# A change to a kernel

A Trainium2 kernel in raw Bass. Each change is traced through the code before it is run; then its result is given, and at the end why.

## The inputs

From the reference program:

~~~python
D_MODEL = 1024
BATCH = 1
SEQ = 1024
DEPTH = 1
N_MEM = 256
RET_HEADS = 4
RET_DV = D_MODEL // 2 // RET_HEADS
RET_DK = RET_DV // 2
RET_QK_W = RET_HEADS * RET_DK
RET_V_W = RET_HEADS * RET_DV
DIFF_HEADS = 4
DIFF_DH = D_MODEL // 2 // DIFF_HEADS // 2
DIFF_DV = 2 * DIFF_DH
DIFF_QK_W = DIFF_HEADS * 2 * DIFF_DH
DIFF_V_W = DIFF_HEADS * DIFF_DV
MIX_W = RET_V_W + DIFF_V_W
IN_COLS = 2 * RET_QK_W + 2 * RET_V_W + 2 * DIFF_QK_W + DIFF_V_W
XATTN_HEADS = 4
XATTN_DH = D_MODEL // XATTN_HEADS
D_FF = ((8 * D_MODEL // 3 + 127) // 128) * 128
RET_CHUNK = 128
Q_BLOCK = 128
ROPE_BASE = 10000.0
EPS = 1e-6
CHUNK = 64
N_MIXERS = 2
N_POOL_LAYERS = (DEPTH + N_MIXERS - 1) // N_MIXERS
N_GLA_LAYERS = DEPTH // N_MIXERS
POOL_WIDTH = D_MODEL
POOL_WINDOWS = (2, 4, 8, 16)
POOL_GROUPS = len(POOL_WINDOWS)
POOL_GROUP_DIM = POOL_WIDTH // POOL_GROUPS
GLA_HEADS = 4
GLA_KEY_WIDTH = D_MODEL // 2
GLA_VALUE_WIDTH = D_MODEL
GLA_HEAD_K = GLA_KEY_WIDTH // GLA_HEADS
def setup_inputs(seed=0):
    out = dict(first_inputs(seed))
    for name, value in second_inputs(seed + 1).items():
        if name != "x":
            out[name + "_2"] = value
    return out
def setup_inputs(seed=0):
    import zlib
    import numpy as np
    out = dict(_drawn_inputs(seed))
    spreads = {}
    factors = {'ffn1_norm': 4.518,
     'ret_out_norm': 7.858,
     'diff_lq1': 7.277,
     'diff_lk1': 8.0,
     'diff_out_norm': 5.625,
     'xattn_norm': 8.0,
     'mem_norm': 8.0,
     'ffn2_norm': 7.998,
     'norm_w_2': 4.281,
     'pool_group_b_2': 5.313,
     'final_norm_w_2': 7.99,
     'diff_lq2': 8.0,
     'diff_lk2': 8.0}
    for name, (base, spread) in spreads.items():
        noise = np.random.default_rng([zlib.crc32(name.encode()), seed]).standard_normal(out[name].shape)
        drawn = base * np.exp(spread * noise) if base else spread * noise
        out[name] = __import__('jax').numpy.asarray(drawn.astype(out[name].dtype))
    for name, factor in factors.items():
        out[name] = (out[name] * factor).astype(out[name].dtype)
    return out
~~~

## The kernel

This version passes the check below. Parts that the changes do not touch are left out, as marked.

~~~python
from contextlib import ExitStack
import numpy as np
import concourse.bass as bass
from concourse import mybir
ALU = mybir.AluOpType
ACT = mybir.ActivationFunctionType
AX = mybir.AxisListType
F32 = mybir.dt.float32
F32R = mybir.dt.float32r
P = 128
S = 1024
D = 1024
KT = D // P
TT = S // P
# ... lines 15 to 19 left out
H = 4
EPS = 1e-6
LAMBDA_INIT = 0.2
DIFF_SCALE = 0.125
# ... lines 24 to 52 left out
def plan():
    at, n, u = {}, 0, 0
# ... lines 55 to 68 left out
        at[name] = (n, u)
# ... lines 70 to 73 left out
def build(nc, a, consts, rot, spill, out):
    at = plan()
# ... lines 76 to 79 left out
    with ExitStack() as ctx:
        sem = lambda name: ctx.enter_context(nc.semaphore(name))
# ... lines 82 to 86 left out
        def over(name, shape, dt, offset):
            return nc.alloc_sbuf_tensor_at(name, shape, dt, offset=offset)
        K1 = 1024
# ... lines 90 to 93 left out
        a_r1 = base[0]
# ... lines 95 to 101 left out
        acc, rstd, acc2, rfin = here("acc", [P, S]), here("rstd", [P, S]), here("acc2", [P, S]), here("rfin", [P, S])
# ... lines 103 to 105 left out
        ident_r, mask_r = here("ident_r", [P, P], F32R), here("mask_r", [P, P], F32R)
        lamv = here("lamv", [P, 2])
        small = here("small", [P, 64])
        assert base[0] <= nc.sbuf_usable_end, (base[0], nc.sbuf_usable_end)
        ident, ones = cst[:, C_ID:C_ID + P], cst[:, C_ONES:C_ONES + P]
# ... lines 111 to 114 left out
        pb = over("pb", [P, 8, S], F32, a_xt)
        pa_f, pb_f = pa[:].rearrange("p t n -> p (t n)"), pb[:].rearrange("p t n -> p (t n)")
        y = over("y", [P, 8, S], F32, a_r0)
        y_f = y[:].rearrange("p t n -> p (t n)")
        w0 = a_r0 + 32 * K1
        rott = over("rott", [P, 2, S], F32, a_acc)
        qk = over("qk", [P, 4, P], F32, w0 + 8 * K1)
        qkh, qkl = over("qkh", [P, 4, P], F32R, w0 + 10 * K1), over("qkl", [P, 4, P], F32R, w0 + 12 * K1)
        vc = over("vc", [P, 4, P], F32, w0 + 14 * K1)
        rvh, rvl = over("rvh", [P, 4, P], F32R, w0 + 16 * K1), over("rvl", [P, 4, P], F32R, w0 + 18 * K1)
        kz = over("kz", [P, 2, P], F32, w0 + 20 * K1)
        kzh, kzl = over("kzh", [P, 2, P], F32R, w0 + 21 * K1), over("kzl", [P, 2, P], F32R, w0 + 22 * K1)
        inh, inl = over("inh", [P, 4, P], F32R, w0 + 23 * K1), over("inl", [P, 4, P], F32R, w0 + 25 * K1)
        rs = over("rs", [P, 2, P], F32, w0 + 27 * K1)
        rsh, rsl = over("rsh", [P, 2, P], F32R, w0 + 28 * K1), over("rsl", [P, 2, P], F32R, w0 + 29 * K1)
        rtmp_a = over("rtmp_a", [P, 2, 2, P], F32, w0 + 30 * K1)
        rtmp = [rtmp_a[:, 0], rtmp_a[:, 1]] + [T3[:, c:c + 2 * P].rearrange("p (c n) -> p c n", c=2) for c in (4 * P, 6 * P)]
        inf = T1[:, 0:512].rearrange("p (h n) -> p h n", h=4)
# ... lines 133 to 140 stand in the diff
        vf = over("vf", [P, KT, M], F32, a_acc + 8 * K1)
        memr = over("memr", [P, MT, D], F32, a_acc + 8 * K1)
        qsh, qsl = (over(nm, [P, 2, KT, P], F32R, w0 + 16 * K1 + 8 * K1 * i) for i, nm in enumerate(("qsh", "qsl")))
        pxh, pxl = (over(nm, [P, 2, KT, P], F32R, a_r0 + 8 * K1 * i) for i, nm in enumerate(("pxh", "pxl")))
        ex = (T1, T2)
        outrow = (T1, T2)
        fgain, frow = acc, acc2
        ps = ctx.enter_context(nc.psum_tensor("ps", [P, 4, S], F32))
        bank = lambda b: ps[:, b // 2, (b % 2) * 512:(b % 2) * 512 + 512]
        s_cst, s_vec, s_lrow, s_x, s_rot, s_mem, s_frow = map(sem, ("s_cst", "s_vec", "s_lrow", "s_x", "s_rot", "s_mem", "s_frow"))
        s_raw = [sem("s_raw0"), sem("s_raw1")]
        s_whi, s_wlo = sem("s_whi"), sem("s_wlo")
        s_mm, s_evac = sem("s_mm"), sem("s_evac")
        s_setup_act, s_setup_dve, s_lam = sem("s_setup_act"), sem("s_setup_dve"), sem("s_lam")
        s_sqrt, s_rstd, s_sq2, s_acc2 = map(sem, ("s_sqrt", "s_rstd", "s_sq2", "s_acc2"))
        s_ahi, s_alo, s_sq, s_acc = sem("s_ahi"), sem("s_alo"), sem("s_sq"), sem("s_acc")
        s_silu, s_h, s_hhi, s_hlo = sem("s_silu"), sem("s_h"), sem("s_hhi"), sem("s_hlo")
        s_spill, s_reload = sem("s_spill"), sem("s_reload")
        s_dve, s_pool = sem("s_dve"), sem("s_pool")
        s_out = [sem("s_out0"), sem("s_out1")]
        (s_sg, s_rotd, s_qkh, s_qkl, s_vtr, s_ktr, s_vh, s_vl, s_kz, s_kzh, s_kzl, s_inner, s_inf, s_inh,
         s_inl, s_kv, s_r, s_rh, s_rl, s_o, s_rsq, s_rms, s_rroot, s_on, s_ytr, s_y) = map(sem, (
             "s_sg", "s_rotd", "s_qkh", "s_qkl", "s_vtr", "s_ktr", "s_vh", "s_vl", "s_kz", "s_kzh", "s_kzl",
             "s_inner", "s_inf", "s_inh", "s_inl", "s_kv", "s_r", "s_rh", "s_rl", "s_o", "s_rsq", "s_rms",
             "s_rroot", "s_on", "s_ytr", "s_y"))
        (s_dqh, s_dql, s_vt, s_dvtr, s_dvh, s_dvl, s_s, s_nm, s_exp, s_a, s_t, s_pth, s_ptl, s_pv, s_dsq,
# ... lines 167 to 172 stand in the diff
         s_xe, s_xn, s_xt, s_xph, s_xpl, s_xpv, s_xy, s_xyl, s_qc) = map(sem, (
             "s_msq", "s_mms", "s_mroot", "s_mn", "s_mhi", "s_mlo", "s_khi", "s_klo", "s_vf", "s_vxh", "s_vxl",
             "s_qh", "s_ql", "s_xs", "s_xnm", "s_xe", "s_xn", "s_xt", "s_xph", "s_xpl", "s_xpv", "s_xy", "s_xyl", "s_qc"))
        s_pd, s_phi, s_plo, s_psilu, s_pq, s_yy, s_fsq, s_fms, s_froot, s_fo = map(sem, (
            "s_pd", "s_phi", "s_plo", "s_psilu", "s_pq", "s_yy", "s_fsq", "s_fms", "s_froot", "s_fo"))
        def weights(name):
            return a[name].rearrange("l (k p) n -> p (l k) n", p=P)
        def landed(u):
            rotary = max(0, min(2, (u - U["win"]) // 2 + 1))
            return 16 * (u // 2 + 1 + (H - 1) * rotary)
        block = ctx.enter_context(nc.Block())
        @block.sync
        def _(sp):
            sp.dma_start(cst[:], consts).then_inc(s_cst, 16)
            xv = a["x"].rearrange("b (t p) d -> p (b t) d", p=P)
            for t in range(0, TT, 2):
                sp.dma_start(xin[:, t:t + 2], xv[:, t:t + 2]).then_inc(s_x, 16)
            vectors = (("ffn1_norm", G_FFN1), ("mix_norm", G_MIX), ("xattn_norm", G_X), ("mem_norm", G_MEM),
                       ("ffn2_norm", G_FFN2), ("norm_w_2", G_NORM2), ("pool_scale_2", G_PS))
            for name, row in vectors:
                sp.dma_start(grow[row:row + KT, :], a[name].rearrange("l (k p) -> (l k) p", p=P)).then_inc(s_vec, 16)
            sp.dma_start(grow[G_FIN:G_FIN + KT, :], a["final_norm"].rearrange("(k p) -> k p", p=P)).then_inc(s_vec, 16)
            sp.dma_start(grow[G_PB:G_PB + KT, :], a["pool_group_b_2"].rearrange("l g (k p) -> (l g k) p", p=P)).then_inc(s_vec, 16)
            sp.dma_start(grow[G_RET:G_RET + H, :], a["ret_out_norm"].rearrange("l h p -> (l h) p")).then_inc(s_vec, 16)
            sp.dma_start(grow[G_DIFF:G_DIFF + H, :], a["diff_out_norm"].rearrange("l h p -> (l h) p")).then_inc(s_vec, 16)
            for i, name in enumerate(("diff_lq1", "diff_lk1", "diff_lq2", "diff_lk2")):
                sp.dma_start(lrow[0:1, i, :], a[name]).then_inc(s_lrow, 16)
            def load(u, j, src, kn=KT, first=False):
                if not first:
                    sp.wait_ge(s_wlo, u - 1)
                sp.dma_start(raw[:, j, 0:kn], src).then_inc(s_raw[j], 16)
            def ffn(f, first):
                wg, wu = weights(f + "_w_gate"), weights(f + "_w_up")
                wd = weights(f + "_w_down")
                for c, (t0, k) in enumerate(CHUNKS):
# ... lines 208 to 217 left out
                    with sp.Fori(0, 2) as i:
                        for j in range(4):
                            load(u + 4 * i + j, j % 2, wd[:, t0:t0 + k, bass.ds(i * (4 * P) + j * P, P)], k)
            def project(u, w, count, col0=0):
                with sp.Fori(0, count // 4) as i:
                    for j in range(4):
                        load(u + 4 * i + j, j % 2, w[:, :, bass.ds(i * (4 * P) + (col0 + j * P), P)])
            ffn("ffn1", True)
            win = weights("w_in")
            for j in range(4):
                sp.wait_ge(s_wlo, U["win"] + j - 1)
                for h in range(H):
                    col = (j // 2) * 256 + 64 * h + 32 * (j % 2)
                    sp.dma_start(raw[:, j % 2, :, 32 * h:32 * h + 32], win[:, :, col:col + 32]).then_inc(s_raw[j % 2], 16)
            sp.wait_ge(s_acc, R_FFN1 + KT)
            sp.dma_start(spill, xt[:]).then_inc(s_spill, 16)
            project(U["win"] + 4, win, 20, 4 * P)
            def project_units(name, w, js):
                for j in js:
                    load(U[name] + j, j % 2, w[:, :, j * P:(j + 1) * P])
# ... lines 238 to 245 stand in the diff
            project(U["wkv"], weights("xattn_wkv"), 2 * KT)
            project(U["wo"], weights("xattn_wo"), KT)
            ffn("ffn2", False)
            win2 = weights("pool_in_w_2")
            project(U["pool_u"], win2, KT)
            wg2 = a["pool_group_w_2"].rearrange("l g (k p) n -> p (l g) k n", p=P)
            for g in range(4):
# ... lines 253 to 257 left out
                if g == 0:
                    sp.wait_ge(s_mm, N["pool_stat"] + 2)
                    sp.dma_start(frow[0:1, :], a["final_norm_w_2"].rearrange("(o d) -> o d", o=1)).then_inc(s_frow, 16)
            project(U["pool_out"], weights("pool_out_w_2"), KT)
            for t in range(TT):
                sp.wait_ge(s_evac, N["final"] + t + 1)
                sp.dma_start(out[0, t * P:(t + 1) * P, :], outrow[t % 2]).then_inc(s_out[t % 2], 16)
            for j in range(2):
                sp.wait_ge(s_out[j], 16 * TT // 2)
        @block.tensor
        def _(pe):
# ... lines 269 to 272 left out
            def product(out_ap, pairs, first=True, last=True):
                for i, (lhs, rhs) in enumerate(pairs):
                    mm = pe.matmul(out_ap, lhs, rhs, start=first and i == 0, stop=last and i == len(pairs) - 1,
                                   skip_group_check=True)
                return mm
            def unit(n, u, j, slot, rh, rl, kts=range(KT), cols=S, ready=None):
                slot_free(n)
                pe.wait_ge(s_wlo, u + 1)
                for i, k in enumerate(kts):
                    if ready:
                        pe.wait_ge(ready[0], ready[1] + i + 1)
                    for p, (w, x) in enumerate(((w_hi, rh), (w_hi, rl), (w_lo, rh))):
                        for c0, c1 in HALVES:
                            if c0 >= cols:
                                continue
                            c1 = min(c1, cols)
# ... lines 289 to 329 left out
            def retention_scores(i, first):
# ... lines 331 to 342 left out
                for h in range(H):
                    rows = slice(32 * h, 32 * h + 32)
# ... lines 345 to 351 left out
            def retention_output(i, first):
# ... lines 353 to 364 left out
                for h in range(H):
                    rows = slice(32 * h, 32 * h + 32)
# ... lines 367 to 376 left out
            def retention_turn(i, first):
# ... lines 378 to 380 left out
                for h in range(H):
                    mm = pe.transpose(bank(7)[:, h * P:(h + 1) * P], on[:, h], ident)
# ... lines 383 to 388 left out
                retention_output(i, False)
                retention_scores(i + 1, False)
                retention_turn(i, False)
            retention_output(TT - 1, False)
# ... lines 393 to 455 stand in the diff
            pe.wait_ge(s_mn, 1)
            for q in range(2):
                n = N["memt"] + q
                slot_free(n)
                for k in range(4):
                    for t in range(MT):
                        c = k * M + t * P
                        mm = pe.transpose(ps[:, n % 4, c:c + P], memr[:, t, (4 * q + k) * P:(4 * q + k + 1) * P], ident)
# ... lines 464 to 466 left out
            for t in range(MT):
# ... lines 468 to 470 left out
                for k in range(KT):
                    mm = pe.transpose(ps[:, n % 4, k * P:(k + 1) * P], vf[:, k, t * P:(t + 1) * P], ident)
# ... lines 473 to 540 left out
        def _(act):
# ... lines 542 to 565 left out
            def ffn(f, hh, pairs0, residual):
# ... lines 567 to 569 left out
                for c, (t0, k) in enumerate(CHUNKS):
                    n0, u0 = N[f"{f}_up{c}"], U[f"{f}_up{c}"]
                    with act.Fori(0, k // 2) as i:
                        for q in range(2):
# ... lines 574 to 579 left out
                            act.activation(hh_f[:, bass.ds(i * (2 * S) + q * S, S)], T1, ACT.Copy).then_inc(s_hhi, 1)
# ... lines 581 to 592 left out
            act.activation(mask_r[:], cst[:, C_MASK:C_MASK + P], ACT.Copy).then_inc(s_setup_act, 1)
            act.wait_ge(s_dve, 2)
            act.activation(small[0:1, 2:4], small[0:1, 0:2], ACT.Exp).then_inc(s_setup_act, 1)
            for m in range(KT):
                split_residual(N["xt"] + m, R_XT, m, r0h, gain[:, G_FFN1:G_FFN1 + KT])
            for u in range(2):
                act.wait_ge(s_raw[u], 16)
                act.activation(w_hi[:, u], raw[:, u], ACT.Copy).then_inc(s_whi, 1)
# ... lines 601 to 609 left out
            def retention_split(i, first):
# ... lines 611 to 613 left out
                act.activation(qkh[:], qk[:], ACT.Copy).then_inc(s_qkh, 1)
                act.wait_ge(s_vtr, i + 1)
                act.activation(rvh[:], bank(4).rearrange("p (h n) -> p h n", h=4), ACT.Copy).then_inc(s_vh, 1)
                act.wait_ge(s_kz, i + 1)
                act.activation(kzh[:], kz[:], ACT.Copy).then_inc(s_kzh, 1)
            def retention_scores(i):
                act.wait_ge(s_inf, i + 1)
                act.activation(inh[:], inf, ACT.Copy).then_inc(s_inh, 1)
            def retention_norm(i):
                act.wait_ge(s_o, i + 1)
                act.activation(rsq, bank(6).rearrange("p (h n) -> p h n", h=4), ACT.Square).then_inc(s_rsq, 1)
# ... lines 625 to 627 left out
            def retention_state(i):
                act.wait_ge(s_r, i + 1)
                act.activation(rsh[:], rs[:], ACT.Copy).then_inc(s_rh, 1)
# ... lines 631 to 637 left out
            retention_scores(0)
            retention_step(0)
            with act.Fori(1, TT - 1) as i:
                retention_step(i)
            retention_norm(TT - 1)
# ... lines 643 to 662 stand in the diff
                else:
                    q, k = pa_f[:, bass.ds(i * S + 12 * S, S)], pb_f[:, bass.ds(i * S, S)]
                    act.wait_ge(s_s, 16 * i)
# ... lines 666 to 695 stand in the diff
                act.activation((T3, T2)[t], memr[:, t], ACT.Square, accum_out=small[:, t:t + 1]).then_inc(s_msq, 1)
            act.wait_ge(s_mms, 1)
            act.activation(small[:, 4:6], small[:, 2:4], ACT.Sqrt).then_inc(s_mroot, 1)
            for m in range(KT):
                step(N["wout"] + m, U["wout"] + m, m % 2)
# ... lines 701 to 703 left out
            with act.Fori(0, 2) as i:
                for j in range(4):
# ... lines 706 to 708 left out
                    act.activation(r1h_f[:, bass.ds(i * (4 * S) + j * S, S)], T1, ACT.Copy).then_inc(s_qh, 1)
            for q in range(2):
                n = N["memt"] + q
                act.wait_ge(s_mm, n + 1)
                for k in range(4):
                    act.activation(memh[:, 4 * q + k], ps[:, n % 4, k * M:(k + 1) * M], ACT.Copy,
                                   scale=gain[:, G_MEM + 4 * q + k:G_MEM + 4 * q + k + 1]).then_inc(s_mhi, 1)
            for m in range(2 * KT):
                n = N["wkv"] + m
                step(n, U["wkv"] + m, m % 2)
                if m < KT:
                    act.activation(kxh[:, m], ps[:, n % 4, 0:M], ACT.Copy).then_inc(s_khi, 1)
            for t in range(MT):
                n = N["vt"] + t
                act.wait_ge(s_mm, n + 1)
                act.activation(vxh[:, t], ps[:, n % 4], ACT.Copy).then_inc(s_vxh, 1)
            def xexp(i, par, first):
# ... lines 726 to 728 left out
                for h in range(H):
                    ins = act.activation(ex[par][:, h * M:(h + 1) * M], ps[:, 3 * par, h * M:(h + 1) * M], ACT.Exp, scale=XATTN_SCALE,
                                         bias=small[:, 16 + h:17 + h], accum_out=small[:, 20 + h:21 + h])
                ins.then_inc(s_xe, 1)
            def xweights(i, par, first):
# ... lines 734 to 736 left out
                act.activation(pxh[:, par].rearrange("p k n -> p (k n)"), ps[:, 1], ACT.Copy).then_inc(s_xph, 1)
            def xout(i, at):
                act.wait_ge(s_xpv, i + 1)
                act.activation(r1h[:, :, at], ps[:, 2].rearrange("p (k n) -> p k n", k=KT), ACT.Copy).then_inc(s_xy, 1)
# ... lines 741 to 765 left out
            for t in range(KT):
                step(N["pool_u"] + t, U["pool_u"] + t, t % 2)
                act.wait_ge(s_pd, t + 1)
                act.activation(r1h[:, t], (T3, T2)[t // 2 % 2], ACT.Copy).then_inc(s_phi, 1)
# ... lines 770 to 789 left out
        def _(dve):
# ... lines 791 to 831 left out
            def ffn(f, hh, hl, pairs0, split):
# ... lines 833 to 836 left out
                for c, (t0, k) in enumerate(CHUNKS):
                    n0, u0 = N[f"{f}_up{c}"], U[f"{f}_up{c}"]
                    with dve.Fori(0, k // 2) as i:
                        for q in range(2):
# ... lines 841 to 848 left out
                            at_t = bass.ds(i * (2 * S) + q * S, S)
# ... lines 850 to 890 left out
            for u in range(2):
                dve.wait_ge(s_whi, u + 1)
                dve.tensor_tensor(w_lo[:, u], raw[:, u], w_hi[:, u].bitcast(F32), ALU.subtract).then_inc(s_wlo, 1)
# ... lines 894 to 905 left out
            def retention_split(i):
                dve.wait_ge(s_qkh, i + 1)
                dve.tensor_tensor(qkl[:], qk[:], qkh[:].bitcast(F32), ALU.subtract).then_inc(s_qkl, 1)
                dve.wait_ge(s_ktr, i + 1)
                dve.tensor_tensor(kz[:], bank(5)[:, 0:2 * P].rearrange("p (c n) -> p c n", c=2), zeta, ALU.mult).then_inc(s_kz, 1)
                dve.wait_ge(s_vh, i + 1)
                dve.tensor_tensor(rvl[:], bank(4).rearrange("p (h n) -> p h n", h=4), rvh[:].bitcast(F32), ALU.subtract).then_inc(s_vl, 1)
                dve.wait_ge(s_kzh, i + 1)
                dve.tensor_tensor(kzl[:], kz[:], kzh[:].bitcast(F32), ALU.subtract).then_inc(s_kzl, 1)
            def retention_scores(i):
                dve.wait_ge(s_inner, i + 1)
                scores = ps[:, 0].rearrange("p (b h n) -> p h b n", b=2, h=4)[:, 0:2]
# ... lines 918 to 920 left out
                dve.tensor_tensor(inl[:], inf, inh[:].bitcast(F32), ALU.subtract).then_inc(s_inl, 1)
            def retention_state(i, first):
                dve.wait_ge(s_kv, i + 1)
                for c in range(2):
                    for h in range(H):
                        rows, kv = slice(32 * h, 32 * h + 32), bank(2 + c)[32 * h:32 * h + 32, h * P:(h + 1) * P]
# ... lines 927 to 932 left out
            def split_state(i):
                dve.wait_ge(s_rh, i + 1)
                dve.tensor_tensor(rsl[:], rs[:], rsh[:].bitcast(F32), ALU.subtract).then_inc(s_rl, 1)
            def mean_squares(i):
                dve.wait_ge(s_rsq, i + 1)
                dve.tensor_reduce(small[:, 12:16], rsq, AX.X, ALU.add).then_inc(s_ra, 1)
# ... lines 939 to 941 left out
                dve.tensor_scalar(small[:, 4:8], small[:, 56:60], EPS, None, ALU.add).then_inc(s_rms, 1)
# ... lines 943 to 950 left out
            def retention_gate(i, at):
                dve.wait_ge(s_ytr, i + 1)
                dve.tensor_tensor(y[:, 0:4, at], bank(7).rearrange("p (h n) -> p h n", h=4), pa[:, 8:12, at], ALU.mult).then_inc(s_y, 1)
            def retention_step(i, at, first):
# ... lines 955 to 960 left out
                retention_gate(i, at)
            dve.wait_ge(s_sg, 1)
            retention_split(0)
            retention_scores(0)
            retention_step(0, slice(0, P), True)
            with dve.Fori(1, TT - 1) as i:
                retention_step(i, bass.ds(i * P, P), False)
# ... lines 968 to 1010 stand in the diff
                dve.wait_ge(s_dqh, 2 * i + 1)
# ... lines 1012 to 1040 stand in the diff
                    dve.scalar_tensor_tensor(out=xl[:, k], in0=src[:, k], scalar=1.0 if g is None else g[:, k:k + 1],
                                             in1=xh[:, k].bitcast(F32), op0=ALU.mult, op1=ALU.subtract).then_inc(s_ylo, 1)
            split_output(0, y, r1h, r1l, ygain)
            dve.wait_ge(s_msq, MT)
            dve.tensor_scalar(small[:, 2:4], small[:, 0:2], 1.0 / D, EPS, ALU.mult, ALU.add).then_inc(s_mms, 1)
# ... lines 1046 to 1057 left out
            with dve.Fori(0, 2) as i:
                for j in range(4):
# ... lines 1060 to 1063 left out
                    dve.tensor_tensor(r1l_f[:, at_q], T1, r1h_f[:, at_q].bitcast(F32), ALU.subtract).then_inc(s_ql, 1)
# ... lines 1065 to 1073 left out
            for m in range(2 * KT):
                n = N["wkv"] + m
                step(n, U["wkv"] + m, m % 2)
                if m < KT:
                    dve.wait_ge(s_khi, m + 1)
                    dve.tensor_tensor(kxl[:, m], ps[:, n % 4, 0:M], kxh[:, m].bitcast(F32), ALU.subtract).then_inc(s_evac, 1)
                else:
                    dve.tensor_copy(vf[:, m - KT], ps[:, n % 4, 0:M]).then_inc(s_evac, 1)
            for t in range(MT):
                dve.wait_ge(s_vxh, t + 1)
                dve.tensor_tensor(vxl[:, t], ps[:, (N["vt"] + t) % 4], vxh[:, t].bitcast(F32), ALU.subtract).then_inc(s_evac, 1)
            def xmax(i, par):
                dve.wait_ge(s_xs, i + 1)
                dve.tensor_reduce(small[:, 52:56], ps[:, 3 * par].rearrange("p (h n) -> p h n", h=H), AX.X, ALU.max).then_inc(s_xa, 1)
                dve.wait_ge(s_xa, 2 * i + 1)
                dve.tensor_scalar(small[:, 16:20], small[:, 52:56], -XATTN_SCALE, None, ALU.mult).then_inc(s_xnm, 1)
            def xnorm(i, par):
# ... lines 1091 to 1094 left out
                dve.tensor_tensor(v, v, small[:, 48:52].unsqueeze(2).to_broadcast([P, H, M]), ALU.mult).then_inc(s_xn, 1)
            def xweights(i, par):
                dve.wait_ge(s_xph, i + 1)
                dve.tensor_tensor(pxl[:, par].rearrange("p k n -> p (k n)"), ps[:, 1],
                                  pxh[:, par].rearrange("p k n -> p (k n)").bitcast(F32), ALU.subtract).then_inc(s_xpl, 1)
            def xout(i, at):
                dve.wait_ge(s_xy, i + 1)
                dve.tensor_tensor(r1l[:, :, at], ps[:, 2].rearrange("p (k n) -> p k n", k=KT), r1h[:, :, at].bitcast(F32),
                                  ALU.subtract).then_inc(s_xyl, 1)
# ... lines 1104 to 1243 left out
~~~

## The check

Each version is built for the chip and then run in the instruction-level simulator with its race detector on. The run must end, and the outputs must be finite and agree with the reference within bounds. A version can fail by a data race, a semaphore race, a deadlock, NaN or inf, wrong values, a read of memory that it has not written, or a refusal by the build. The simulator fills memory that was never written with NaN and refuses most reads of bytes that still belong to an earlier tile.

## Change 1, to the kernel above

~~~diff
--- before.py
+++ after.py
@@ -133,8 +133,9 @@
         rsq = T2[:, 0:512].rearrange("p (h n) -> p h n", h=4)
         on = T3[:, 0:512].rearrange("p (h n) -> p h n", h=4)
         dqh, dql, dkh, dkl = (over(nm, [P, S], F32R, w0 + 4 * K1 * i) for i, nm in enumerate(("dqh", "dql", "dkh", "dkl")))
-        dvh, dvl = (over(nm, [P, TT, P], F32R, w0 + 4 * K1 * (4 + i)) for i, nm in enumerate(("dvh", "dvl")))
-        pth, ptl = (over(nm, [P, 2, TT, P], F32R, a_r1 + 8 * K1 * i) for i, nm in enumerate(("pth", "ptl")))
+        dv = over("dv", [P, TT, 2, P], F32R, w0 + 16 * K1)
+        pth, ptl = (over(nm, [P, 4, TT, P], F32R, a_r1 + 16 * K1 * i) for i, nm in enumerate(("pth", "ptl")))
+        turned, raw_out = acc2, rfin
         e = ((T1, T2), (acc[:], rstd[:]))
         memh, meml, kxh, kxl = (over(nm, [P, KT, M], F32R, a_r0 + 8 * K1 * i) for i, nm in enumerate(("memh", "meml", "kxh", "kxl")))
         vxh, vxl = (over(nm, [P, MT, D], F32R, w0 + 8 * K1 * i) for i, nm in enumerate(("vxh", "vxl")))
@@ -167,6 +168,7 @@
          s_dms, s_droot, s_don, s_dytr, s_dy) = map(sem, (
              "s_dqh", "s_dql", "s_vt", "s_dvtr", "s_dvh", "s_dvl", "s_s", "s_nm", "s_exp", "s_a", "s_t",
              "s_pth", "s_ptl", "s_pv", "s_dsq", "s_dms", "s_droot", "s_don", "s_dytr", "s_dy"))
+        s_oc, s_oadd = sem("s_oc"), sem("s_oadd")
         s_rtile, s_itile, s_ms2, s_ra, s_mx, s_da, s_dn, s_xa = map(sem, ("s_rtile", "s_itile", "s_ms2", "s_ra", "s_mx", "s_da", "s_dn", "s_xa"))
         s_yhi, s_ylo = sem("s_yhi"), sem("s_ylo")
         (s_msq, s_mms, s_mroot, s_mn, s_mhi, s_mlo, s_khi, s_klo, s_vf, s_vxh, s_vxl, s_qh, s_ql, s_xs, s_xnm,
@@ -238,8 +240,9 @@
             project_units("wout", weights("w_out"), (0, 1))
             sp.wait_ge(s_evac, N["win"] + 24)
             sp.dma_start(rott[:], rot).then_inc(s_rot, 16)
-            sp.wait_ge(s_dy, H)
+            sp.wait_ge(s_dql, H)
             sp.dma_start(xt[:], spill).then_inc(s_reload, 16)
+            sp.wait_ge(s_dy, 2 * H)
             sp.dma_start(memr[:], a["mem"].rearrange("b (t p) d -> p (b t) d", p=P)).then_inc(s_mem, 16)
             project_units("wout", weights("w_out"), range(2, KT))
             project(U["wq"], weights("xattn_wq"), KT)
@@ -393,63 +396,81 @@
             retention_turn(TT - 1, False)
             pe.wait_ge(s_y, TT)
             pe.sem_inc(s_t, 2)
-            def scores(i, t):
+            def scores(i, t, c):
                 g = 8 * i + t
                 w = (t + 1) * P
-                if t == 0:
-                    pe.wait_ge(s_dql, i + 1)
-                for c in range(2):
-                    rows = slice(64 * c, 64 * c + 64)
-                    pe.wait_ge(s_exp, 2 * g + c + 1)
-                    for c0 in range(0, w, 512):
-                        c1 = min(c0 + 512, w)
-                        product(ps[:, c, c0:c1], [(qq[rows, t * P:w], kk[rows, c0:c1])
-                                                  for qq, kk in ((dqh, dkh), (dqh, dkl), (dql, dkh))], last=False)
-                    mm = pe.matmul(ps[:, c, t * P:w], ident_r[:], mask_r[:], start=False, stop=True, skip_group_check=True)
-                    mm.then_inc(s_s, 1)
-            def turn_output(i):
-                pe.wait_ge(s_don, i + 1)
-                for t in range(TT):
-                    mm = pe.transpose(ps[:, 3, t * P:(t + 1) * P], rfin[:, t * P:(t + 1) * P], ident)
-                mm.then_inc(s_dytr, 1)
+                rows = slice(64 * c, 64 * c + 64)
+                pe.wait_ge(s_exp, 2 * g + c + 1)
+                for c0 in range(0, w, 512):
+                    c1 = min(c0 + 512, w)
+                    product(ps[:, c, c0:c1], [(qq[rows, t * P:w], kk[rows, c0:c1])
+                                              for qq, kk in ((dqh, dkh), (dqh, dkl), (dql, dkh))], last=False)
+                mm = pe.matmul(ps[:, c, t * P:w], ident_r[:], mask_r[:], start=False, stop=True, skip_group_check=True)
+                mm.then_inc(s_s, 1)
             def weighted_values(g, t):
                 pe.wait_ge(s_ptl, g + 1)
+                pe.wait_ge(s_oadd, g + 1)
+                o = 256 * (t % 2)
                 for b in range(t + 1):
-                    mm = product(ps[:, 3, t * P:(t + 1) * P], [(pp[:, t % 2, b], vv[:, b]) for pp, vv in (
-                        (pth, dvh), (pth, dvl), (ptl, dvh))], first=(b == 0), last=(b == t))
+                    pe.matmul(bank(6)[:, o:o + 256], pth[:, t % 4, b], dv[:, b].rearrange("p c n -> p (c n)"), start=(b == 0),
+                              stop=False, skip_group_check=True)
+                    mm = pe.matmul(bank(6)[:, o:o + P], ptl[:, t % 4, b], dv[:, b, 0], start=False, stop=(b == t),
+                                   skip_group_check=True)
                 mm.then_inc(s_pv, 1)
+            def turn_weights(i, t):
+                g = 8 * i + t
+                pe.wait_ge(s_a, g + 1)
+                if t == 0:
+                    pe.wait_ge(s_dvl, i + 1)
+                else:
+                    pe.wait_ge(s_ptl, g)
+                for b in range(t + 1):
+                    mm = pe.transpose(ps[:, 2, b * P:(b + 1) * P], e[t % 2][1][:, b * P:(b + 1) * P], ident)
+                mm.then_inc(s_t, 1)
+            def turn_output(i, half):
+                if half == 0:
+                    pe.wait_ge(s_don, i + 1)
+                else:
+                    pe.wait_ge(s_dy, 2 * i + 1)
+                for t in range(4):
+                    c = (4 * half + t) * P
+                    mm = pe.transpose(bank(7)[:, t * P:(t + 1) * P], turned[:, c:c + P], ident)
+                mm.then_inc(s_dytr, 1)
             def head(i, first):
-                scores(i, 0)
+                if not first:
+                    weighted_values(8 * i - 2, TT - 2)
+                pe.wait_ge(s_dql, i + 1)
+                scores(i, 0, 0)
+                scores(i, 0, 1)
+                scores(i, 1, 0)
                 pe.wait_ge(s_vt, i + 1)
                 if not first:
                     pe.wait_ge(s_ptl, 8 * i)
                 for t in range(TT):
                     mm = pe.transpose(ps[:, 2, t * P:(t + 1) * P], T3[:, t * P:(t + 1) * P], ident)
                 mm.then_inc(s_dvtr, 1)
-                for t in range(TT):
-                    g = 8 * i + t
+                if not first:
+                    weighted_values(8 * i - 1, TT - 1)
+                scores(i, 1, 1)
+                turn_weights(i, 0)
+                for t in range(1, TT):
                     if t + 1 < TT:
-                        scores(i, t + 1)
-                    pe.wait_ge(s_a, g + 1)
-                    if t == 0:
-                        pe.wait_ge(s_dvl, i + 1)
-                    else:
-                        pe.wait_ge(s_ptl, g)
-                    for b in range(t + 1):
-                        mm = pe.transpose(ps[:, 2, b * P:(b + 1) * P], e[t % 2][1][:, b * P:(b + 1) * P], ident)
-                    mm.then_inc(s_t, 1)
-                    if t == 0 and not first:
-                        turn_output(i - 1)
-                    if t == 1 and not first:
-                        pe.wait_ge(s_dy, i)
-                    if t >= 1:
-                        weighted_values(g - 1, t - 1)
-                weighted_values(8 * i + TT - 1, TT - 1)
+                        scores(i, t + 1, 0)
+                    if t >= 2:
+                        weighted_values(8 * i + t - 2, t - 2)
+                    if t + 1 < TT:
+                        scores(i, t + 1, 1)
+                    if t in (4, 5) and not first:
+                        turn_output(i - 1, t - 4)
+                    turn_weights(i, t)
             head(0, True)
             with pe.Fori(1, H) as i:
                 head(i, False)
-            turn_output(H - 1)
-            pe.wait_ge(s_dy, H)
+            weighted_values(8 * H - 2, TT - 2)
+            weighted_values(8 * H - 1, TT - 1)
+            turn_output(H - 1, 0)
+            turn_output(H - 1, 1)
+            pe.wait_ge(s_dy, 2 * H)
             units("wout", KT, r1h, r1l, ready=(s_ylo, 0))
             stat("wq_stat", [(acc, s_acc, R_WOUT + KT)])
             units("wq", KT, r0h, r0l, ready=(s_alo, R_WOUT))
@@ -643,20 +664,24 @@
             retention_root(TT - 1)
             act.wait_ge(s_y, TT)
             act.sem_inc(s_exp, 2)
-            def exps(i, t):
+            def exps(i, t, c):
                 w = (t + 1) * P
-                for c in range(2):
-                    act.wait_ge(s_nm, 2 * (8 * i + t) + c + 1)
-                    act.wait_ge(s_t, 8 * i + t + 1)
-                    col = 2 * (t % 2) + c
-                    act.activation(e[t % 2][c][:, 0:w], ps[:, c, 0:w], ACT.Exp, bias=small[:, 16 + col:17 + col],
-                                   scale=DIFF_SCALE, accum_out=small[:, 20 + col:21 + col]).then_inc(s_exp, 1)
+                act.wait_ge(s_nm, 2 * (8 * i + t) + c + 1)
+                act.wait_ge(s_t, 8 * i + t + 1)
+                col = 2 * (t % 2) + c
+                act.activation(e[t % 2][c][:, 0:w], ps[:, c, 0:w], ACT.Exp, bias=small[:, 16 + col:17 + col],
+                               scale=DIFF_SCALE, accum_out=small[:, 20 + col:21 + col]).then_inc(s_exp, 1)
             def square_output(i):
-                act.wait_ge(s_pv, 8 * i + TT)
-                act.activation(acc2[:], ps[:, 3], ACT.Square).then_inc(s_dsq, 1)
+                act.wait_ge(s_oadd, 8 * i + TT + 2)
+                act.activation(turned[:], raw_out[:], ACT.Square).then_inc(s_dsq, 1)
             def root_output(i):
                 act.wait_ge(s_dms, i + 1)
                 act.activation(small[:, 32:40], small[:, 24:32], ACT.Sqrt).then_inc(s_droot, 1)
+            def split_weights(g, t, reused):
+                act.wait_ge(s_t, g + 3)
+                if reused:
+                    act.wait_ge(s_pv, g - 3)
+                act.activation(pth[:, t % 4, 0:t + 1].rearrange("p t n -> p (t n)"), ps[:, 2, 0:(t + 1) * P], ACT.Copy).then_inc(s_pth, 1)
             def head(i, first):
                 if first:
                     q, k = pa_f[:, 12 * S:13 * S], pb_f[:, 0:S]
@@ -666,30 +691,35 @@
                     act.wait_ge(s_y, TT)
                 act.activation(dqh[:], q, ACT.Copy).then_inc(s_dqh, 1)
                 act.activation(dkh[:], k, ACT.Copy).then_inc(s_dqh, 1)
-                exps(i, 0)
-                if not first:
-                    square_output(i - 1)
+                if not first:
+                    split_weights(8 * i - 1, TT - 1, True)
+                exps(i, 0, 0)
+                exps(i, 0, 1)
+                exps(i, 1, 0)
                 act.wait_ge(s_dvtr, i + 1)
-                act.activation(dvh[:].rearrange("p t n -> p (t n)"), ps[:, 2], ACT.Copy).then_inc(s_dvh, 1)
-                if not first:
-                    root_output(i - 1)
-                for t in range(TT):
-                    g = 8 * i + t
-                    w = (t + 1) * P
+                if not first:
+                    act.wait_ge(s_pv, 8 * i)
+                act.activation(dv[:, :, 0], ps[:, 2].rearrange("p (t n) -> p t n", t=TT), ACT.Copy).then_inc(s_dvh, 1)
+                for t in range(1, TT):
+                    split_weights(8 * i + t - 1, t - 1, t > 4 or not first)
+                    exps(i, t, 1)
                     if t + 1 < TT:
-                        exps(i, t + 1)
-                    act.wait_ge(s_t, g + 3)
-                    act.activation(pth[:, t % 2, 0:t + 1].rearrange("p t n -> p (t n)"), ps[:, 2, 0:w], ACT.Copy).then_inc(s_pth, 1)
+                        exps(i, t + 1, 0)
+                    if t == 1 and not first:
+                        square_output(i - 1)
+                    if t == 2 and not first:
+                        root_output(i - 1)
             head(0, True)
             with act.Fori(1, H) as i:
                 head(i, False)
+            split_weights(8 * H - 1, TT - 1, True)
             square_output(H - 1)
             root_output(H - 1)
             def split_output(count, src, xh, g=None):
                 for k in range(KT):
                     scale = g[:, k:k + 1] if g is not None else 1.0
                     act.activation(xh[:, k], src[:, k], ACT.Copy, scale=scale).then_inc(s_yhi, 1)
-            act.wait_ge(s_dy, H)
+            act.wait_ge(s_dy, 2 * H)
             split_output(0, y, r1h, ygain)
             act.wait_ge(s_mem, 16)
             for t in range(MT):
@@ -968,43 +998,58 @@
             mean_squares(TT - 1)
             normalize(TT - 1)
             retention_gate(TT - 1, slice((TT - 1) * P, TT * P))
-            def maxima(i, t):
-                for c in range(2):
-                    k = 2 * (8 * i + t) + c
-                    col = 2 * (t % 2) + c
-                    dve.wait_ge(s_s, k + 1)
-                    dve.tensor_reduce(small[:, 52 + c:53 + c], ps[:, c, 0:(t + 1) * P], AX.X, ALU.max).then_inc(s_mx, 1)
-                    dve.wait_ge(s_mx, k + 1)
-                    dve.tensor_scalar(small[:, 16 + col:17 + col], small[:, 52 + c:53 + c], -DIFF_SCALE, None, ALU.mult).then_inc(s_nm, 1)
+            def maximum(i, t, c):
+                k = 2 * (8 * i + t) + c
+                col = 2 * (t % 2) + c
+                dve.wait_ge(s_s, k + 1)
+                dve.tensor_reduce(small[:, 52 + c:53 + c], ps[:, c, 0:(t + 1) * P], AX.X, ALU.max).then_inc(s_mx, 1)
+                dve.wait_ge(s_mx, k + 1)
+                dve.tensor_scalar(small[:, 16 + col:17 + col], small[:, 52 + c:53 + c], -DIFF_SCALE, None, ALU.mult).then_inc(s_nm, 1)
             def combine(i, t):
                 g = 8 * i + t
                 e0, e1 = (x[:, 0:(t + 1) * P] for x in e[t % 2])
+                sum0 = small[:, 20 + 2 * (t % 2):21 + 2 * (t % 2)]
                 dve.wait_ge(s_exp, 2 * g + 4)
                 dve.reciprocal(small[:, 48:50], small[:, 20 + 2 * (t % 2):22 + 2 * (t % 2)]).then_inc(s_da, 1)
                 dve.wait_ge(s_da, 3 * g + 1)
-                dve.tensor_tensor(small[:, 50:52], small[:, 48:50], lamv[:], ALU.mult).then_inc(s_da, 1)
-                dve.wait_ge(s_da, 3 * g + 2)
-                dve.tensor_scalar(e0, e0, small[:, 50:51], None, ALU.mult).then_inc(s_da, 1)
+                dve.scalar_tensor_tensor(out=small[:, 50:51], in0=sum0, scalar=lamv[:, 1:2], in1=small[:, 49:50], op0=ALU.mult,
+                                         op1=ALU.mult).then_inc(s_da, 1)
+                dve.tensor_copy(small[:, t:t + 1], small[:, 48:49]).then_inc(s_da, 1)
                 dve.wait_ge(s_da, 3 * g + 3)
-                dve.scalar_tensor_tensor(out=e1, in0=e1, scalar=small[:, 51:52], in1=e0, op0=ALU.mult, op1=ALU.add).then_inc(s_a, 1)
-            def split_weights(i, t):
-                dve.wait_ge(s_pth, 8 * i + t + 1)
-                dve.tensor_tensor(ptl[:, t % 2, 0:t + 1].rearrange("p t n -> p (t n)"), ps[:, 2, 0:(t + 1) * P],
-                                  pth[:, t % 2, 0:t + 1].rearrange("p t n -> p (t n)").bitcast(F32), ALU.subtract).then_inc(s_ptl, 1)
+                dve.scalar_tensor_tensor(out=e1, in0=e1, scalar=small[:, 50:51], in1=e0, op0=ALU.mult, op1=ALU.add).then_inc(s_a, 1)
+            def keep_sums(i):
+                dve.tensor_copy(small[:, 56:64], small[:, 0:8])
+                dve.tensor_tensor(small[:, 8:16], small[:, 0:8], small[:, 0:8], ALU.mult).then_inc(s_dn, 1)
+            def split_weights(g, t):
+                dve.wait_ge(s_pth, g + 1)
+                dve.tensor_tensor(ptl[:, t % 4, 0:t + 1].rearrange("p t n -> p (t n)"), ps[:, 2, 0:(t + 1) * P],
+                                  pth[:, t % 4, 0:t + 1].rearrange("p t n -> p (t n)").bitcast(F32), ALU.subtract).then_inc(s_ptl, 1)
+            def add_output(g, t):
+                o = 256 * (t % 2)
+                at_t = slice(t * P, (t + 1) * P)
+                dve.wait_ge(s_pv, g + 1)
+                dve.tensor_copy(raw_out[:, at_t], bank(6)[:, o + P:o + 2 * P]).then_inc(s_oc, 1)
+                dve.wait_ge(s_oc, g + 1)
+                dve.tensor_tensor(raw_out[:, at_t], raw_out[:, at_t], bank(6)[:, o:o + P], ALU.add).then_inc(s_oadd, 1)
             def mean_square(i):
                 dve.wait_ge(s_dsq, i + 1)
-                dve.tensor_reduce(small[:, 40:48], acc2[:].rearrange("p (t n) -> p t n", t=TT), AX.X, ALU.add).then_inc(s_dn, 1)
-                dve.wait_ge(s_dn, 2 * i + 1)
-                dve.tensor_scalar(small[:, 24:32], small[:, 40:48], 1.0 / P, EPS, ALU.mult, ALU.add).then_inc(s_dms, 1)
+                dve.tensor_reduce(small[:, 40:48], turned[:].rearrange("p (t n) -> p t n", t=TT), AX.X, ALU.add).then_inc(s_dn, 1)
+                dve.wait_ge(s_dn, 5 * i + 2)
+                dve.scalar_tensor_tensor(out=small[:, 40:48], in0=small[:, 40:48], scalar=1.0 / P, in1=small[:, 8:16], op0=ALU.mult,
+                                         op1=ALU.mult).then_inc(s_dn, 1)
+                dve.wait_ge(s_dn, 5 * i + 3)
+                dve.tensor_scalar(small[:, 24:32], small[:, 40:48], EPS, None, ALU.add).then_inc(s_dms, 1)
             def normalize_output(i):
                 dve.wait_ge(s_droot, i + 1)
                 dve.reciprocal(small[:, 40:48], small[:, 32:40]).then_inc(s_dn, 1)
-                dve.wait_ge(s_dn, 2 * i + 2)
-                dve.tensor_tensor(rfin[:].rearrange("p (t n) -> p t n", t=TT), ps[:, 3].rearrange("p (t n) -> p t n", t=TT),
+                dve.wait_ge(s_dn, 5 * i + 4)
+                dve.tensor_tensor(small[:, 40:48], small[:, 40:48], small[:, 56:64], ALU.mult).then_inc(s_dn, 1)
+                dve.wait_ge(s_dn, 5 * i + 5)
+                dve.tensor_tensor(turned[:].rearrange("p (t n) -> p t n", t=TT), raw_out[:].rearrange("p (t n) -> p t n", t=TT),
                                   small[:, 40:48].unsqueeze(2).to_broadcast([P, TT, P]), ALU.mult).then_inc(s_don, 1)
-            def keep_output(i, at):
-                dve.wait_ge(s_dytr, i + 1)
-                dve.tensor_copy(y_f[:, at], ps[:, 3]).then_inc(s_dy, 1)
+            def keep_output(i, half, at):
+                dve.wait_ge(s_dytr, 2 * i + half + 1)
+                dve.tensor_copy(y_f[:, at], bank(7)).then_inc(s_dy, 1)
             def head(i, first):
                 q, k, v = (bass.ds(i * S + c * S, S) if not first else slice(c * S, (c + 1) * S) for c in (12, 0, 4))
                 dve.tensor_copy(T3, pb_f[:, v]).then_inc(s_vt, 1)
@@ -1012,29 +1057,49 @@
                 dve.tensor_tensor(dql[:], pa_f[:, q], dqh[:].bitcast(F32), ALU.subtract)
                 dve.wait_ge(s_dqh, 2 * i + 2)
                 dve.tensor_tensor(dkl[:], pb_f[:, k], dkh[:].bitcast(F32), ALU.subtract).then_inc(s_dql, 1)
-                maxima(i, 0)
-                if not first:
-                    mean_square(i - 1)
+                if not first:
+                    split_weights(8 * i - 1, TT - 1)
+                maximum(i, 0, 0)
+                maximum(i, 0, 1)
+                if not first:
+                    add_output(8 * i - 2, TT - 2)
+                combine(i, 0)
+                maximum(i, 1, 0)
+                if not first:
+                    add_output(8 * i - 1, TT - 1)
                 dve.wait_ge(s_dvh, i + 1)
-                dve.tensor_tensor(dvl[:].rearrange("p t n -> p (t n)"), ps[:, 2], dvh[:].rearrange("p t n -> p (t n)").bitcast(F32),
+                dve.tensor_tensor(dv[:, :, 1], ps[:, 2].rearrange("p (t n) -> p t n", t=TT), dv[:, :, 0].bitcast(F32),
                                   ALU.subtract).then_inc(s_dvl, 1)
-                for t in range(TT):
-                    if t >= 1:
-                        split_weights(i, t - 1)
+                maximum(i, 1, 1)
+                for t in range(1, TT):
+                    if t + 1 < TT:
+                        maximum(i, t + 1, 0)
+                    split_weights(8 * i + t - 1, t - 1)
                     combine(i, t)
                     if t + 1 < TT:
-                        maxima(i, t + 1)
-                    if t == 0 and not first:
-                        normalize_output(i - 1)
-                    if t == 1 and not first:
-                        keep_output(i - 1, bass.ds(i * S + 3 * S, S))
-                split_weights(i, TT - 1)
+                        maximum(i, t + 1, 1)
+                    if not first:
+                        if t == 1:
+                            mean_square(i - 1)
+                        if t == 2:
+                            normalize_output(i - 1)
+                        if t in (4, 5):
+                            keep_output(i - 1, t - 4, bass.ds(i * S + 3 * S + (t - 4) * 512, 512))
+                    if t >= 2:
+                        add_output(8 * i + t - 2, t - 2)
+                dve.wait_ge(s_da, 3 * (8 * i + TT))
+                keep_sums(i)
+            dve.sem_inc(s_oadd, 2)
             head(0, True)
             with dve.Fori(1, H) as i:
                 head(i, False)
+            split_weights(8 * H - 1, TT - 1)
+            add_output(8 * H - 2, TT - 2)
+            add_output(8 * H - 1, TT - 1)
             mean_square(H - 1)
             normalize_output(H - 1)
-            keep_output(H - 1, slice(7 * S, 8 * S))
+            for half in range(2):
+                keep_output(H - 1, half, slice(7 * S + half * 512, 7 * S + (half + 1) * 512))
             def split_output(count, src, xh, xl, g=None):
                 for k in range(KT):
                     dve.wait_ge(s_yhi, count + k + 1)
~~~

### Trace

1. The hunks in order.
 - Buffers: `dv` [P,8,2,128] at w0+16K replaces `dvh`/`dvl`. `pth`/`ptl` grow to four slots, 16 KiB each from `a_r1`. `turned`=acc2, `raw_out`=rfin.
 - Semaphores: `s_oc` and `s_oadd` are added.
 - SP: the xt reload waits `s_dql` H, and memr waits `s_dy` 2H.
 - PE: scores are split per c. `weighted_values` goes to bank 6 in 256-column slots and runs two tiles late. Turned output goes to bank 7 in halves.
 - ACT: exps are split per c, the `split_weights` of a head's last tile is delayed past that head, and squares come from `raw_out`.
 - DVE: `maximum`, `combine`, `keep_sums`, `add_output`, `mean_square`, `normalize_output` and `keep_output` are rewritten, with `sem_inc(s_oadd, 2)`.

2. Space. `dv` takes 8*2*128*4 = 8 KiB, exactly the old pair. `pth` and `ptl` cover a_r1 to a_r1+32K. The address of `pa` is left out. If its 16 tiles start at a_r1, tiles 0..7 are covered, while gates 8..11 start at 32K and diff q 12..15 at 48K. The printed uses read only tiles 8 and up from then on. No allocation grows `base`.

3. Does the earlier xt reload overwrite pb while it is read? The readers are the T3 copy, `dkh` and `dkl`. `s_dql` increments on `dkl`, which waited `s_dqh` 2i+2, and DVE is strict FIFO. At H every reader is finished. memr covers acc2 and rfin; `s_dy` 2H follows the last read of both. Closed.

4. Exp and score counts. `s_exp` starts at 2, so exp index n brings it to n+3. `scores(i,t,c)` waits 2g+c+1, which is exp (t-1,c), the previous reader of `ps[:, c]`. `combine` waits 2g+4, which is both exps of g. `exps` waits `s_t` g+1, which is turn g-2, the last reader of that e buffer. Bias columns 16..19 are rewritten only after scores(t+2,c), hence after exp(t+1,c), so exp(t,c) has read them. Closed.

5. Weight slots. `split_weights(g)` waits `s_t` g+3 (turn g) and `s_pv` g-3 (weighted g-4, the slot's previous user). At g=4 in head 0, t=5 makes `t > 4` true and the wait is 1. At g=8 it is 5. DVE follows through `s_pth`. PE overwrites `ps[:, 2]` only after `s_ptl` g (at t=0, `s_dvl` i+1), or `s_ptl` 8i before the V transposes. `dv[:, :, 0]` waits `s_pv` 8i, so the old values are used up. Closed.

6. Is accumulation in bank 6 broken by `start`? For g=1, b=0, start=True at o=256 clears the bank's bits but not its data. Group 0 at columns 0..255 has already issued its last matmul, since PE goes in program order. Inside a group, the 256-column product sets the bits first, then `ptl` adds to o:o+P. Only o:o+P gets stop=True, and the Trainium skill gives last_mm no effect. The sum is pth*vh + ptl*vh + pth*vl, as before. Values close.

7. Slot reuse. `s_oadd` starts at 2, so add j brings it to j+3. `weighted_values(g)` waits g+1, which is add g-2, the same half of bank 6. Bytes close. `raw_out` of head i-1 is read by `square_output` (wait 8i+2 = add 8i-1) and by `normalize_output` at t=2, before add 8i at the end of t=2. `turned` is rewritten by ACT after `s_oadd` has passed both `keep_output` halves.

8. Does anything order the other half of bank 6? `add_output(g)` reads `bank(6)[:, o + P:o + 2 * P]` and then `bank(6)[:, o:o + P]`. PE's `weighted_values(g+1)` waits only `s_oadd` g+2 = add g-1 and `s_ptl` g+2. Take head 0, g=2. DVE runs add(2) at the end of t=4, after split(3), combine(4) and maximum(5,1). PE reaches weighted(3) at t=5 past these waits:
 - `s_a` 5, which is combine(4);
 - `s_exp` 13, which is exp (5,0), needing maximum(5,0), the first DVE operation of t=4;
 - `s_ptl` 4, which is split(3);
 - `s_oadd` 4, which is add(1).
 
 Every one precedes add(2) in DVE order. Thus PE may write columns 256..511 of bank 6 while DVE reads columns 0..255 of the same bank, on all partitions. In the skill's PSUM page such a pair is a PSUM_COLLISION even with disjoint columns, and must be guarded by bank and quadrant. No printed line closes this.

9. Is the overlap likely in time? After combine(4), DVE still reduces `ps[:, 1, 0:768]` and does a small scalar operation before add(2). PE meanwhile does five transposes and the 896-column scores(6,0), then enters weighted(3), whose four pairs of matmuls span a DVE copy. The two meet easily, though a detector that compares only bytes would see disjoint columns.

10. Statistics. `combine` adds three to `s_da`; the waits 3g+1 and 3g+3 cover reciprocal, factor and copy. `s_dn` gets 1 from `keep_sums`, 2 from `mean_square` and 2 from `normalize_output`; the waits 5i+2, 5i+3, 5i+4 and 5i+5 match. The copy into 56:64 is covered by the increment after it. The scale 1/sum0 is factored out of e0 and returned squared beside EPS, which equals the old result if `lamv[:, 0]` is 1. The lines that write `lamv` are left out.

11. Turned output. PE half 0 waits `s_don` i+1, after the earlier bank 7 reads in DVE order. Half 1 waits `s_dy` 2i+1. DVE keeps them at t=4 and 5, matching PE's t=4 and 5. The totals are 2H at SP, ACT and PE.

12. Deadlock. At head i, PE does weighted(8i-2) from `s_ptl` 8i-1, set in the previous head. It then does scores (0,0), (0,1), (1,0), the V transposes after split(8i-1), and weighted(8i-1). DVE and ACT follow the same order. ACT squares at t=1, DVE means at t=1, ACT roots at t=2 and DVE normalizes at t=2. At the tail, split(31), add(30) and add(31) are all fed. No cycle appears.

13. Weighing. Counts, bytes, values and liveness close on the printed lines. The only open fault is step 8, an unordered PE write against a DVE read in bank 6. Whether the check judges by bank or by byte decides the outcome. Since bank conflicts belong to what counts as a race, the forecast leans to that, with real room for a pass.

Verdict before the run: it fails with a data race (chance of passing: 46 in 100).

### Result

The version failed with a data race.

~~~text
PsumBankConflict: PSUM bank conflict (core 0): DVE READ(ps) and the earlier PE WRITE(ps) both use PSUM bank 6, partitions 0-31, and nothing orders them: the earlier instruction is PE instruction #5033 and engine DVE is only synchronized with PE instructions through #5019.
Prior Instruction I-2949 :  PE Matmult out=[dt.float32@ps_set+3328:[[4096, 128], [1, 128]]] in=[dt.float32r@dv_98_set+256:[[2048, 128], [1, 128]], dt.float32r@ptl_100_set+1152:[[4096, 128], [1, 128]]] start_tensor_calc=False stop_tensor_calc=True tile_size=(128, 128) tile_position=(0, 0)  update:S[s_pv]++1
Current Instruction I-9865 : DVE TensorCopy wait:S[s_pv]>=1 out=[dt.float32@rfin_63_set:[[1024, 128], [1, 128]]] in=[dt.float32@ps_set+3200:[[4096, 128], [1, 128]]]  update:S[s_oc]++1
~~~

## Trying a fix

Step 8 found this fault. In the message, DVE's copy from `ps+3200` is `add_output(0)`, and PE #5033 at `ps+3328` ends `weighted_values(1)`. DVE is ordered only through #5019. One repair is to make each bank 6 group wait for the preceding group's add; bank 7 already holds the turned output.

~~~diff
--- before.py
+++ after.py
@@ -410,5 +410,5 @@
             def weighted_values(g, t):
                 pe.wait_ge(s_ptl, g + 1)
-                pe.wait_ge(s_oadd, g + 1)
+                pe.wait_ge(s_oadd, g + 2)
                 o = 256 * (t % 2)
                 for b in range(t + 1):
~~~

`s_oadd` starts at 2 and add j brings it to j+3, so g+2 means add g-1 and leaves group 0 free. DVE issues that add before anything that depends on weighted g, at head boundaries and in the tail too, so no cycle appears. Bank 7 and the score banks are ordered by their own waits. What remains is a fault hidden so far: the left-out `lamv` lines, the buffer addresses, or values. Chance of passing: 84 in 100.

The patched version failed with a data race.

~~~text
RaceCondition: Single-core race (core 0)
WRITE(rfin_63) without proper synchronization with prior op READ(rfin_63) which is DVE instruction #589, but this WRITE is only synchronized with DVE instructions through #588.
Prior Instruction I-10154 : DVE TensorTensor wait:S[s_dn]>=R[DVE_tmp_10151] out=[dt.float32@acc2_62_set:[[1024, 128], [1, 1024]]] in=[dt.float32@rfin_63_set:[[1024, 128], [1, 1024]], dt.float32@small_71_set+40:[[64, 128], [1, 8], [0, 128]]] op=AluOpType.mult  update:S[s_don]++1
Current Instruction I-10156 : DVE TensorCopy wait:S[s_pv]>=R[DVE_tmp_10041] out=[dt.float32@rfin_63_set:[[1024, 128], [1, 128]]] in=[dt.float32@ps_set+3200:[[4096, 128], [1, 128]]]  update:S[s_oc]++1
~~~

### A second try, on top of the first

The first try's cause was right: the bank 6 conflict is gone, and a fault it hid now shows. DVE's copy in `add_output` writes 128 columns of `rfin_63`, which is `raw_out`. The previous reader is DVE #589, the product in `normalize_output` that writes `acc2_62` and adds 1 to `s_don`; the copy is ordered only through #588. In a looped head, t=2 runs `normalize_output(i - 1)` and then directly `add_output(8 * i, 0)`. That copy's wait on `s_pv` proves nothing about the product just issued. Change 1 set this off by making `raw_out` the product's input, where `ps[:, 3]` stood. DVE must wait for `s_don` before the copy. A wait at the end of `normalize_output` supplies it, with the index at hand; the other printed DVE reuses already have waits between.

~~~diff
--- before.py
+++ after.py
@@ -1048,4 +1048,5 @@
                 dve.tensor_tensor(turned[:].rearrange("p (t n) -> p t n", t=TT), raw_out[:].rearrange("p (t n) -> p t n", t=TT),
                                   small[:, 40:48].unsqueeze(2).to_broadcast([P, TT, P]), ALU.mult).then_inc(s_don, 1)
+                dve.wait_ge(s_don, i + 1)
             def keep_output(i, half, at):
                 dve.wait_ge(s_dytr, 2 * i + half + 1)
~~~

Head h's product brings `s_don` to h+1, so the wait is met by the instruction before it and ends only when `raw_out` has been read. It depends on no other engine, so it adds no cycle, and the next increment comes from a later DVE instruction. In the tail it is harmless. The run had reached only t=2 of a looped head, so the turned output, later heads, the tail, the earlier reload and the values are still untested. Chance of passing: 83 in 100.

The patched version passed the check.

The pass bears out both waits; the patched version was not run on a chip. Together they cure the two faults the runs showed. The `s_oadd` wait gives up the overlap of one tile's `weighted_values` with the preceding tile's `add_output`; one shared bank requires that. The two-tile delay, the four weight slots and the wide product stay. The `s_don` wait holds DVE only for its own product.

## Why change 1 failed

The rule that decides the first fault is on the PSUM page of the Trainium skill and in the message: two engines' accesses to one bank and quadrant must be ordered, whichever columns they touch. By that page, an overlap in time on a chip raises `PSUM_COLLISION` and mostly corrupts the read even at disjoint columns, so a chip can be harmed. Before the change, the groups of a head shared `ps[:, 3]`, but DVE read it only after the square, which waited for all eight, and the next head's first group waited for `s_dy`.

The second fault has its own rule: the check can report a DVE write over bytes that an earlier DVE instruction reads when no wait or explicit drain proves that reader complete; issue order is not taken as proof. Before the change the product read `ps[:, 3]` and wrote `rfin`, and PE overwrote `ps[:, 3]` only after its own wait on `s_don`. The second message shows a missing wait; it does not show that a chip would compute wrong values there, where the later instruction of one in-order queue writes what the earlier one reads.

The trace in hindsight. The forecast was right. Step 8 decided it: it followed weighted(3) against add(2), and its waits recount correctly. The pair that the first message names is the same pattern two tiles earlier, where the initial 2 in `s_oadd` meets the wait. The result settles the doubt in steps 9 and 13: the checker judges this pair by bank, since the named accesses share no column. Step 9's "The two meet easily" is a guess at timing, and the checker needs only the missing order.

Step 13's "The only open fault is step 8" did not hold. Step 7 saw that `normalize_output` reads `raw_out` before add 8i, but took program order on DVE as enough; the second run asked for a wait. Step 2 rested on an assumed address of `pa`, and step 10 on left-out lines that write `lamv`; the patched version passed with both as they are.

To carry over. When two accumulation groups are placed in halves of one PSUM bank on the same partitions and alternated, check that each TensorE write is ordered against the other engines' accesses to the other half too. A wait on the read two tiles back guards the bytes but not the bank. When a buffer becomes the input of a vector instruction, check also that a wait or an explicit drain which proves that instruction complete stands before the same engine rewrites it.
